# A change to a kernel

A Trainium2 kernel in Tile for eight cores. Each change is traced through the code before it is run; then its result is given, and at the end why.

## The inputs

From the reference program:

~~~python
D_MODEL = 1024
BATCH = 1
SEQ = 256
DEPTH = 2
HEAD_DIM = 64
MOBA_HEADS = 8
DSA_HEADS = 8
MOBA_BLOCK = 256
MOBA_TOPK = 3
MOBA_QCHUNK = 32
DSA_TOPK = 256
DSA_QBLOCK = 128
IDX_HEADS = 4
IDX_DIM = 64
REL_BUCKETS = 32
REL_MAX_DIST = 1024
MLA_HEADS = 16
MLA_Q_RANK = 384
MLA_KV_RANK = 256
MLA_NOPE = 64
MLA_ROPE = 32
MLA_V = 64
MLA_QK = MLA_NOPE + MLA_ROPE
MLA_QBLOCK = 128
ROPE_BASE = 10000.0
D_FF_DENSE = 2816
N_EXPERTS = 8
TOP_K = 2
D_FF_EXPERT = 3584
EPS = 1e-6
EVEN_IN_SIZES = [MOBA_HEADS * HEAD_DIM] * 3 + [DSA_HEADS * HEAD_DIM] * 3 + [IDX_HEADS * IDX_DIM, IDX_DIM, IDX_HEADS]
D_IN_EVEN = sum(EVEN_IN_SIZES)
ODD_IN_SIZES = [MLA_Q_RANK, MLA_KV_RANK, MLA_ROPE]
D_IN_ODD = sum(ODD_IN_SIZES)
kernel_name = "hybrid_moba_dsa_mla_moe"
_drawn_inputs = setup_float32
def setup_float32(seed: int = 0) -> dict:
    key = jax.random.key(0)
    ks = iter(jax.random.split(key, 40))
    f32 = jnp.float32
    def w(shape, fan_in):
        return jax.random.normal(next(ks), shape, f32) * (fan_in ** -0.5)
    def gain(shape):
        return 1.0 + 0.1 * jax.random.normal(next(ks), shape, f32)
    NE = (DEPTH + 1) // 2
    NO = DEPTH // 2
    return {
        "x": jax.random.normal(next(ks), (BATCH, SEQ, D_MODEL), f32),
        "rel_bias": 0.5 * jax.random.normal(next(ks), (REL_BUCKETS, MOBA_HEADS + DSA_HEADS), f32),
        "mix_norm_e": gain((NE, D_MODEL)),
        "w_in_e": w((NE, D_MODEL, D_IN_EVEN), D_MODEL),
        "moba_q_norm": gain((NE, HEAD_DIM)),
        "moba_k_norm": gain((NE, HEAD_DIM)),
        "dsa_q_norm": gain((NE, HEAD_DIM)),
        "dsa_k_norm": gain((NE, HEAD_DIM)),
        "w_out_e": w((NE, (MOBA_HEADS + DSA_HEADS) * HEAD_DIM, D_MODEL), (MOBA_HEADS + DSA_HEADS) * HEAD_DIM),
        "ffn_norm_e": gain((NE, D_MODEL)),
        "w_gate_e": w((NE, D_MODEL, D_FF_DENSE), D_MODEL),
        "w_up_e": w((NE, D_MODEL, D_FF_DENSE), D_MODEL),
        "w_down_e": w((NE, D_FF_DENSE, D_MODEL), D_FF_DENSE),
        "mix_norm_o": gain((NO, D_MODEL)),
        "w_in_o": w((NO, D_MODEL, D_IN_ODD), D_MODEL),
        "q_a_norm": gain((NO, MLA_Q_RANK)),
        "kv_a_norm": gain((NO, MLA_KV_RANK)),
        "w_uq": w((NO, MLA_Q_RANK, MLA_HEADS * MLA_QK), MLA_Q_RANK),
        "w_ukv": w((NO, MLA_KV_RANK, MLA_HEADS * (MLA_NOPE + MLA_V)), MLA_KV_RANK),
        "mla_q_norm": gain((NO, MLA_QK)),
        "mla_k_norm": gain((NO, MLA_QK)),
        "w_out_o": w((NO, MLA_HEADS * MLA_V, D_MODEL), MLA_HEADS * MLA_V),
        "ffn_norm_o": gain((NO, D_MODEL)),
        "w_router": w((NO, D_MODEL, N_EXPERTS), D_MODEL),
        "b_router": 0.01 * jax.random.normal(next(ks), (NO, N_EXPERTS), f32),
        "w_gate_o": w((NO, N_EXPERTS, D_MODEL, D_FF_EXPERT), D_MODEL),
        "w_up_o": w((NO, N_EXPERTS, D_MODEL, D_FF_EXPERT), D_MODEL),
        "w_down_o": w((NO, N_EXPERTS, D_FF_EXPERT, D_MODEL), D_FF_EXPERT),
    }
def setup_float32(seed=0):
    import zlib
    import numpy as np
    out = dict(_drawn_inputs(seed))
    spreads = {}
    factors = {}
    for name, (base, spread) in spreads.items():
        noise = np.random.default_rng([zlib.crc32(name.encode()), seed]).standard_normal(out[name].shape)
        drawn = base * np.exp(spread * noise) if base else spread * noise
        out[name] = __import__('jax').numpy.asarray(drawn.astype(out[name].dtype))
    for name, factor in factors.items():
        out[name] = (out[name] * factor).astype(out[name].dtype)
    return out
def setup_inputs():
    return {k: jnp.asarray(v).astype(jnp.bfloat16) for k, v in setup_float32(0).items()}
~~~

## The kernel

This version passes the check below. Parts that the changes do not touch are left out, as marked.

~~~python
import math
import ml_dtypes
import numpy as np
import concourse.bass as bass
import concourse.tile as tile
from concourse import mybir
BF = mybir.dt.bfloat16
F32 = mybir.dt.float32
AF = mybir.ActivationFunctionType
ALU = mybir.AluOpType
AX = mybir.AxisListType
EPS = 1e-6
NEG = -30000.0
GROUPS = [list(range(8))]
CORES = ("core_a", "core_b", "hbm")
def input_shard_spec():
    return {
        "w_gate_e": (None, None, CORES),
        "w_up_e": (None, None, CORES),
        "w_down_e": (None, CORES, None),
        "w_uq": (None, None, CORES),
        "w_ukv": (None, None, CORES),
        "w_gate_o": (None, CORES, None, None),
        "w_up_o": (None, CORES, None, None),
        "w_down_o": (None, CORES, None, None),
    }
def _bucket(d):
    n = np.maximum(d, 0)
    nf = np.maximum(n, 1).astype(np.float32)
    large = 16 + (np.log(nf / np.float32(16)) / np.float32(math.log(64)) * 16).astype(np.int32)
    return np.where(n < 16, n, np.minimum(large, 31))
def _consts():
    i = np.arange(128)
    ident = np.eye(128)
    anti = np.eye(128)[::-1]
    tri = (i[:, None] < i[None, :]).astype(float)
    ones = np.ones((128, 128))
    causal = np.where(i[None, :] > i[:, None], NEG, 0.0)
    bd = np.zeros((128, 128))
    bd[:64, :64] = 1 / 64
    bd[64:, 64:] = 1 / 64
    cb = np.concatenate([ident, anti, tri, ones, causal, bd], 1).astype(ml_dtypes.bfloat16)
    tok = (np.arange(2)[:, None, None] * 128 + np.arange(16)[None, :, None] + np.arange(8)[None, None, :] * 16).reshape(32, 8)
    ct = np.where(np.arange(256)[None, None, :] > tok[:, :, None], -1e30, 0.0).reshape(32, 2048).astype(ml_dtypes.bfloat16)
    iota1 = np.tile(np.arange(1, 257)[None], (128, 1))
    freqs = np.float32(10000.0) ** (-np.arange(16, dtype=np.float32) / 16)
    pos = np.arange(256, dtype=np.float32)
    ang = (pos[:, None] * freqs).astype(np.float32)
    c, s = np.cos(ang), np.sin(ang)
# ... lines 50 to 55 left out
    sel = np.tile(np.eye(32), (4, 1))
# ... lines 57 to 62 left out
def kernel(tc, ins, outs):
    nc = tc.nc
    V, S, G, T, SY = nc.vector, nc.scalar, nc.gpsimd, nc.tensor, nc.sync
# ... lines 66 to 71 left out
    u_dram = nc.dram_tensor("u_scratch", [2, 384], BF)
    with (
        tc.tile_pool(name="big", bufs=18) as big,
        tc.tile_pool(name="keep", bufs=1) as keep,
        tc.tile_pool(name="psum", bufs=8, space=bass.MemoryType.PSUM) as psp,
    ):
        wk0_cm = tc.tile_pool(name="wa", bufs=1)
# ... lines 79 to 83 left out
        def W(name):
            return big.tile([128, 4096], BF, tag="w", name=name)
        def P1(name, dt=F32):
            return psp.tile([128, 512 if dt == F32 else 1024], dt, tag="b", name=name)
        def mm(o, l, r, first, last):
            return T.matmul(o, l, r, start=first, stop=last)
        a1 = W("a1")
# ... lines 91 to 98 left out
        cb = keep.tile([128, 768], BF, name="cb")
        S.dma_start(out=cb[:], in_=cb_d[:])
        for t in range(2):
            SY.dma_start(out=x_sb[:, t, :], in_=x_src[t * 128:(t + 1) * 128, :])
        rb = wk0.tile([33, 2], BF, name="rb")
        rb_src = ins["rel_bias"].rearrange("b (g h) -> b g h", g=2)
        oh = wk0.tile([33, 384], BF, name="oh")
        V.memset(rb[:], 1.0)
        cf = keep.tile([128, 736], F32, name="cf")
        grow = wk0.tile([64, 128], BF, name="grow")
        V.memset(grow[:], 0.0)
        grow0 = wk0.tile([8, 128], BF, name="grow0")
        S.dma_start(out=grow0[:], in_=ins["mix_norm_e"][0].rearrange("(k p) -> k p", p=128))
        S.dma_start(out=oh[:], in_=oh_d[:])
        grow1 = wk0.tile([2, 128], BF, name="grow1")
        for i, (a, b) in enumerate((("moba_q_norm", "dsa_q_norm"), ("moba_k_norm", "dsa_k_norm"))):
            G.dma_start(out=grow1[i:i + 1, 0:64], in_=ins[a][0:1, :])
            G.dma_start(out=grow1[i:i + 1, 64:128], in_=ins[b][0:1, :])
        G.dma_start(out=cf[:], in_=cf_d[:])
        ident, anti, tri, ones, causal, bd64 = (cb[:, i * 128:(i + 1) * 128] for i in range(6))
        identf = cf[:, 0:128]
        iota1 = cf[:, 128:384]
        csT = cf[:, 384:640]
        dup = cf[:, 640:704]
        sel4 = cf[:, 704:736]
        wi_t = W("wi")
        wi = wi_t[:, 0:2592].rearrange("p (k c) -> p k c", k=8)
        w_in = ins["w_in_e"][0].rearrange("(k p) c -> p k c", p=128)
        for g in range(2):
            SY.dma_start(out=rb[0:32, g:g + 1], in_=rb_src[:, g, bass.ds(pid, 1)])
        SY.dma_start(out=wi, in_=w_in[:, :, 3072:3396])
# ... lines 130 to 138 left out
        ctab = wk0.tile([32, 256], BF, name="ctab")
        SY.dma_start(out=ctab[:], in_=ct_d[:, bass.ds(pid * 256, 256)])
# ... lines 141 to 146 left out
        xo = keep.tile([32, 1024], BF, name="xo", tag="sh2k")
        SY.dma_start(out=xo[:], in_=x_src[bass.ds(pid * 32, 32), :])
# ... lines 149 to 154 left out
        wr = keep.tile([128, 8, 8], BF, name="wr")
        G.dma_start(out=wr[:], in_=ins["w_router"][0].rearrange("(k p) e -> p k e", p=128))
        br = keep.tile([32, 8], BF, name="br")
        G.dma_start(out=br[:], in_=ins["b_router"][0:1, :].broadcast_to([32, 8]))
        def after(dma, name):
            tc.add_manual_dep(dma.ins, name, mybir.DependencyInfo(mybir.DependencyClass.Sync, mybir.DependencyReason.DATA), reason="weight window")
# ... lines 161 to 163 left out
        mg, mu, md = [], [], []
        chunks = [(l, n_, c) for c in range(7) for l, n_ in ((mg, "mg"), (mu, "mu"))] + [(md, "md", c) for c in range(8)]
        def load_chunks(n, gate=None):
            for i in range(n):
                lst, nm, c = chunks.pop(0)
                t = W(f"{nm}{c}")
                if nm == "md":
                    v = t[:, 0:3584].rearrange("p (q d) -> p q d", q=14)
                    src_ = wd_src[:, (c % 2) * 14:(c % 2) * 14 + 14, (c // 2) * 256:(c // 2) * 256 + 256]
                else:
                    v = t[:].rearrange("p (k f) -> p k f", k=8)
                    src_ = (wg_src if nm == "mg" else wu_src)[:, :, c * 512:(c + 1) * 512]
                dma = SY.dma_start(out=v, in_=src_)
                if gate is not None:
                    after(dma, gate.ins.name)
                lst.append(v)
        oT_all = keep.tile([128, 8, 32], BF, name="oT_all", tag="oTa")
        h1_all = keep.tile([128, 8, 256], BF, name="h1_all", tag="s4a")
        rs1 = keep.tile([128, 256], BF, name="rs1")
        c_all_t = keep.tile([128, 2048], BF, name="c_all", tag="s4b")
        c_all = c_all_t[:, 0:1536].rearrange("p (m t) -> p m t", m=6)
        hall = keep.tile([128, 2, 1024], BF, name="hall", tag="s4h")
        call = keep.tile([128, 2, 16], BF, name="call")
        zero = keep.tile([128, 128], BF, name="zero")
        G.memset(zero[:], 0.0)
        wk5 = keep.tile([128, 8, 128], BF, name="wk5")
        G.memset(wk5[:, :, 32:64], 0.0)
        wuqx = keep.tile([128, 3, 2, 128], BF, name="wuqx")
        gq96 = keep.tile([128, 1], F32, name="gq96")
        caus2 = keep.tile([128, 128], BF, name="caus2")
        xoT = keep.tile([128, 8, 32], F32, name="xoT", tag="rA")
        def exchange(o, i, kind, pattern, stream, **sizes):
            kw = {kind: pattern}
            if sizes:
                kw["sizes"] = sizes
            if kind == "reduce":
                kw["op"] = ALU.add
            tcx = tc.collective(
                replica_groups=GROUPS, shared_outs=[o], shared_ins=[i] if kind == "reduce" else [], sems=1, stream=stream)
            with tcx as cc:
                (recv,) = cc.sems
                inc = cc.remote_dma_broadcast_einops(o, i, remote_sem=recv, **kw)
                cc.wait_inc(recv, inc, acquire=[o], acquire_for_writing=[i] if kind == "reduce" else [])
        if True:
            wk = wk0
            zz = wk.tile([128, 256], BF, name="zz")
# ... lines 210 to 215 left out
            gT0 = wk.tile([128, 8], F32, name="gT0")
            V.tensor_copy(out=gT0[:], in_=pg0[:, 0:8])
            ssx = wk.tile([128, 2], F32, name="ssx")
            junk = a3[:, 0:1024]
            junk2 = a3[:, 1024:2048]
            epst = keep.tile([128, 1], F32, name="epst")
# ... lines 222 to 233 left out
            u_sb = wk.tile([2, 384], BF, name="u_sb")
            S.activation(u_sb[:], pu[0:2, 0:384], AF.Copy)
            SY.dma_start(out=u_dram[:], in_=u_sb[:])
            hank = wk.tile([128, 2, 256], BF, name="hank")
# ... lines 238 to 242 left out
            ho = wk.tile([128, 2, 8, 32], BF, name="ho")
# ... lines 244 to 246 left out
            lnx = wk.tile([128, 2], F32, name="lnx")
            rsx = wk.tile([128, 2], F32, name="rsx")
            S.activation(lnx[:], ssx[:], AF.Ln, bias=epst[:], scale=1.0 / 1024)
            S.activation(rsx[:], lnx[:], AF.Exp, scale=-0.5)
            dg = wk.tile([128, 2, 3, 128], BF, name="dg")
# ... lines 252 to 259 left out
            S.activation(rsrow, prs[0:64, 0:256], AF.Copy)
            pik = P1("pik")
            for hl, hT in ((0, hTh), (1, hTl)):
                for k in range(8):
                    mm(pik[0:64, 0:256], wi[:, k, 256:320], hT[:, k, :], hl == 0 and k == 0, hl == 1 and k == 7)
            piq = P1("piq")
            for h in range(4):
                for hl in range(2):
                    for k in range(8):
                        mm(piq[0:64, h * 32:(h + 1) * 32], wi[:, k, h * 64:(h + 1) * 64], ho[:, hl, k, :], hl == 0 and k == 0, hl == 1 and k == 7)
            piw = P1("piw")
            for h in range(4):
                for hl in range(2):
                    for k in range(8):
                        mm(piw[h * 32:(h + 1) * 32, 0:1], ho[:, hl, k, :], wi[:, k, 320 + h:321 + h], hl == 0 and k == 0, hl == 1 and k == 7)
            ikf = wi_t[0:64, 3584:4096].bitcast(F32)
            ikh = wk.tile([64, 256], BF, name="ikh")
            ikl = wk.tile([64, 256], BF, name="ikl")
            V.tensor_tensor(ikf, pik[0:64, 0:256], rsrow, ALU.mult)
            S.activation(ikh[:], ikf, AF.Copy)
            V.tensor_tensor(ikl[:], ikf, ikh[:], ALU.subtract)
            iqh = wk.tile([64, 128], BF, name="iqh")
            iql = wk.tile([64, 128], BF, name="iql")
            S.activation(iqh[:], piq[0:64, 0:128], AF.Copy)
            V.tensor_tensor(iql[:], piq[0:64, 0:128], iqh[:], ALU.subtract)
            iw = wk.tile([128, 1], F32, name="iw")
            V.tensor_copy(out=iw[:], in_=piw[:, 0:1])
            psx = P1("psx")
            mm(psx[:, 0:256], iqh[:], ikh[:], True, False)
            mm(psx[:, 0:256], iql[:], ikh[:], False, False)
            mm(psx[:, 0:256], iqh[:], ikl[:], False, True)
            rl = wk.tile([128, 256], F32, name="rl")
            V.tensor_scalar(rl[:], psx[:, 0:256], 0.0, iw[:], ALU.max, ALU.mult)
            psm = P1("psm")
            mm(psm[0:32, 0:256], sel4, rl[:], True, False)
            mm(psm[0:32, 0:256], ident[0:32, 0:32], ctab[:], False, True)
            sc = [wk.tile([32, 256], F32, name=f"sc{i}") for i in range(2)]
            m8 = wk.tile([32, 8], F32, name="m8")
# ... lines 298 to 302 left out
            mown = wk.tile([32, 256], BF, name="mown")
            mask_i = V.tensor_scalar(mown[:], src_, -2e38, NEG, ALU.is_ge, ALU.mult)
            tc.keep_in_program_order(mask_i)
            maskb = wk.tile([128, 2, 256], BF, name="maskb")
            exchange(maskb[:], mown[:], "repeat", "R (j u) f -> S (R u) j f", "xm", j=2)
            def load_rows(src, name, n):
                t = W(name)
                v = t[:, 0:n * src.shape[-1]].rearrange("p (k c) -> p k c", k=n)
                return t, v
# ... lines 312 to 340 left out
            gT1 = wk.tile([128, 2], F32, name="gT1")
            S.activation(gT1[:], pg1[:, 0:2], AF.Copy)
            gq8 = wk.tile([128, 1], F32, name="gq8")
            G.tensor_scalar(gq8[:], gT1[:, 0:1], 0.125, None, ALU.mult)
            vee = wk.tile([128, 2], F32, name="vee")
# ... lines 346 to 361 left out
            lnq = wk.tile([128, 512], F32, name="lnq")
# ... lines 363 to 375 left out
            v_sb = wk.tile([128, 2, 128], BF, name="v_sb")
# ... lines 377 to 380 left out
            gT = keep.tile([128, 64], F32, name="gT")
# ... lines 382 to 391 left out
            after(SY.dma_start(out=wo_v[0][:, 0:2], in_=src_o[:, 0:2, :]), mask_i.ins.name)
            def load_woo(g_i):
                after(SY.dma_start(out=wo_v[0][:, 2:4], in_=src_o[:, 2:4, :]), g_i.ins.name)
                after(SY.dma_start(out=wo_v[1], in_=src_o[:, 4:8, :]), g_i.ins.name)
            pl_dst = keep.tile([128, 256], BF, name="oTp", tag="oTsend")
            def attention(pool, heads, oTp, tag, rq=None):
                po = P1("po" + tag)
                segs = [[P1(f"pl{tag}{hi}{t}")[:, 0:128 * (t + 1)] for t in range(2)] for hi in range(2)]
                nmx = pool.tile([128, 2, 2], F32, name=f"nmx{tag}")
                sm = pool.tile([128, 2, 2], F32, name=f"sm{tag}")
                rc = pool.tile([128, 2, 2], F32, name=f"rc{tag}")
                pfs = [wuu_t[:, 1088 + hi * 768:1856 + hi * 768].bitcast(F32) if tag == "o" else a3[:, 2048 + hi * 768:2816 + hi * 768].bitcast(F32) for hi in range(2)]
                pbs = [pool.tile([128, 384], BF, name=f"pb{tag}{hi}") for hi in range(2)]
                for hi, (q, k, extra, vf) in enumerate(heads):
                    for t in range(2):
                        ex = extra(t)
                        mm(segs[hi][t], q[:, t * 128:(t + 1) * 128], k[:, 0:128 * (t + 1)], True, not ex)
                        for i, (l, r_, c0) in enumerate(ex):
                            mm(segs[hi][t][:, c0:], l, r_, False, i == len(ex) - 1)
                for t in range(2):
                    for hi in range(2):
                        V.tensor_reduce(nmx[:, hi, t:t + 1], segs[hi][t], AX.X, ALU.max, negate=True)
                        if rq is not None:
                            r1 = rq[:, hi * 2 + t:hi * 2 + t + 1]
                            V.tensor_tensor(nmx[:, hi, t:t + 1], nmx[:, hi, t:t + 1], r1, ALU.mult)
                        kw = {} if rq is None else {"scale": r1}
                        cs_ = slice(t * 128, t * 128 + 128 * (t + 1))
                        S.activation(pfs[hi][:, cs_], segs[hi][t], AF.Exp, bias=nmx[:, hi, t:t + 1], accum_out=sm[:, hi, t:t + 1], **kw)
                for t in range(2):
                    for hi in range(2):
                        cs_ = slice(t * 128, t * 128 + 128 * (t + 1))
                        V.reciprocal(rc[:, hi, t:t + 1], sm[:, hi, t:t + 1])
                        V.tensor_scalar(pbs[hi][:, cs_], pfs[hi][:, cs_], rc[:, hi, t:t + 1], None, ALU.mult)
                pts = []
                for hi in range(2):
                    ptp = P1(f"pt{tag}{hi}", BF)
                    for i in range(3):
                        T.transpose(ptp[:, i * 128:(i + 1) * 128], pbs[hi][:, i * 128:(i + 1) * 128], ident)
                    pts.append(ptp)
                for hi, (q, k, extra, vf) in enumerate(heads):
                    pt = pool.tile([128, 384], BF, name=f"ptb{tag}{hi}")
                    if hi == 0:
                        S.activation(pt[:], pts[hi][:, 0:384], AF.Copy)
                    else:
# ... lines 436 to 441 left out
                    if hi == 1:
                        if tag == "o":
                            load_chunks(2, i_)
                        else:
                            load_woo(i_)
            def ex_m(t):
                return [(anti, hank[:, 0, 128 - t * 128:256], 0)]
            def ex_d(t):
                return [(anti, hank[:, 1, 128 - t * 128:256], 0), (ident, maskb[:, t, 0:128 * (t + 1)], 0)]
            attention(wk, [
# ... lines 452 to 456 left out
        def out_proj(wk, o_all, wts, resT, name):
            pw = P1("pw" + name)
            for m in range(8):
                for k in range(8):
                    mm(pw[:, m * 32:(m + 1) * 32], wts[k][:, m * 128:(m + 1) * 128], o_all[:, k, :], k == 0, k == 7)
            xn = keep.tile([128, 8, 32], F32, name="xn" + name, tag="rB")
            V.tensor_tensor(xn[:], pw[:, 0:256].rearrange("p (k t) -> p k t", k=8), resT, ALU.add)
            return xn
        def rms_T(wk, xn, gname, name):
            sq = wk.tile([128, 8, 32], BF, name="sq" + name)
# ... lines 467 to 474 left out
            xg = wk.tile([128, 8, 32], F32, name="xg" + name)
            g0 = gcol[gname]
            V.tensor_tensor(xg[:], xn[:], gT[:, g0:g0 + 8].unsqueeze(2).broadcast_to([128, 8, 32]), ALU.mult)
            ve = wk.tile([128, 32], F32, name="ve" + name)
            rs = wk.tile([128, 32], F32, name="rs" + name)
# ... lines 480 to 482 left out
        with tc.tile_pool(name="wb", bufs=1) as wk:
# ... lines 484 to 491 left out
            h1 = wk.tile([128, 8, 32], BF, name="h1")
# ... lines 493 to 497 left out
            act = wk.tile([128, 3, 256], BF, name="act")
            for f in range(3):
# ... lines 500 to 504 left out
                sg = wk.tile([128, 256], F32, name=f"sg{f}")
# ... lines 506 to 511 left out
            ysb = wk.tile([128, 8, 8, 32], BF, name="ysb")
# ... lines 513 to 526 left out
            gd = wk.tile([128, 2, 32], BF, name="gd")
            S.activation(gd[:, 0, :], ysb[:, 7, 7, :], AF.Copy)
            i_ = V.tensor_copy(out=gd[:, 1, :], in_=gd[:, 0, :])
            load_chunks(2, i_)
            exchange(rs1[:], ysb[:].rearrange("p s m t -> p s (m t)"), "reduce", "R p S f -> S p f", "x2")
        with tc.tile_pool(name="wc", bufs=1) as wk:
            x2 = keep.tile([128, 8, 32], F32, name="x2", tag="rA")
            V.tensor_tensor(x2[:], x1[:], rs1[:].rearrange("p (k t) -> p k t", k=8), ALU.add)
            g0 = gcol["mix_norm_o"]
            h2 = wk.tile([128, 8, 32], BF, name="h2")
            V.tensor_tensor(h2[:], x2[:], gT[:, g0:g0 + 8].unsqueeze(2).broadcast_to([128, 8, 32]), ALU.mult)
            sq2 = wk.tile([128, 8, 32], BF, name="sq2")
            S.activation(sq2[:], x2[:], AF.Square)
# ... lines 540 to 547 left out
            ve2 = wk.tile([128, 32], F32, name="ve2")
            rs2_ = wk.tile([128, 32], F32, name="rs2_")
            S.activation(ve2[:], pss2[:, 0:32], AF.Ln, bias=epst[:], scale=1.0 / 1024)
            S.activation(rs2_[:], ve2[:], AF.Exp, scale=-0.5)
            vep = wk.tile([128, 32], F32, name="vep")
            V.tensor_scalar(vep[:], pss2[:, 0:32], EPS / 1024, EPS * EPS, ALU.mult, ALU.add)
            csq = wk.tile([128, 5, 32], BF, name="csq")
# ... lines 555 to 560 left out
            c_my = wk.tile([128, 6, 32], BF, name="c_my")
            V.memset(c_my[:, 5, :], 0.0)
            z5 = wk.tile([128, 32], F32, name="z5")
# ... lines 564 to 569 left out
            cg_ = wk.tile([128, 5, 32], F32, name="cg_")
            g0 = gcol["q_a_norm"]
            V.tensor_tensor(cg_[:], pcv[:, 0:5, :], gT[:, g0:g0 + 5].unsqueeze(2).broadcast_to([128, 5, 32]), ALU.mult)
            lnc = wk.tile([128, 2, 32], F32, name="lnc")
            rsc = wk.tile([128, 2, 32], F32, name="rsc")
# ... lines 575 to 594 left out
            sqk = wk.tile([64, 2, 256], BF, name="sqk_o")
            sqq = wk.tile([96, 512], BF, name="sqq_o")
            sqp = wk.tile([32, 256], BF, name="sqp_o")
            rk = wk.tile([128, 2, 256], F32, name="rk")
            kt = wk.tile([128, 2, 256], BF, name="kt")
# ... lines 600 to 605 left out
            zq = wk.tile([128, 2, 256], BF, name="zq")
# ... lines 607 to 618 left out
            rq = wk.tile([128, 4], F32, name="rq")
# ... lines 620 to 627 left out
            vb = wk.tile([128, 2, 128], BF, name="vb")
            S.activation(vb[:], pvv, AF.Copy)
            def ex_c(t):
                return [(ident, caus2[:], 128 * t)]
            oT2_all = keep.tile([128, 8, 32], BF, name="oT2_all", tag="oTa")
            oT2 = keep.tile([128, 256], BF, name="oT2", tag="oTsend")
# ... lines 634 to 637 left out
        wd_cm = tc.tile_pool(name="wd", bufs=1)
        wk = wd_cm.__enter__()
        if True:
            xe_t = wk.tile([128, 4096], BF, name="xe")
            G.memset(xe_t[:, 2048:4096], 0.0)
            sgs = [wk.tile([128, 256], F32, name=f"msg{i}") for i in range(2)]
# ... lines 644 to 648 left out
            sq3 = wk.tile([128, 8, 32], BF, name="sq3")
            S.activation(sq3[:], x3[:], AF.Square)
            xgh = wk.tile([128, 8, 32], BF, name="xgh")
            xgf = wk.tile([128, 8, 32], F32, name="xgf")
            xgl = wk.tile([128, 8, 32], BF, name="xgl")
# ... lines 654 to 666 left out
            hmy = wk.tile([32, 1024], BF, name="hmy")
            ln3 = wk.tile([32, 1], F32, name="ln3")
            rs3 = wk.tile([32, 1], F32, name="rs3")
            S.activation(ln3[:], pss3[0:32, 0:1], AF.Ln, bias=epst[0:32], scale=1.0 / 1024)
            S.activation(rs3[:], ln3[:], AF.Exp, scale=-0.5)
            lm = wk.tile([32, 16], F32, name="lm")
# ... lines 673 to 675 left out
            nm1 = wk.tile([32, 1], F32, name="nm1")
            V.tensor_scalar(nm1[:], mx8[:, 0:1], -1.0, None, ALU.mult)
            em = wk.tile([32, 16], F32, name="em")
            em_i = S.activation(em[:], lm[:], AF.Exp, bias=nm1[:])
            tc.keep_in_program_order(em_i)
            S.activation(hmy[:, 0:512], pht[0:32, 0:512], AF.Copy, scale=rs3[:])
            V.tensor_scalar(hmy[:, 512:1024], pht[0:32, 512:1024], rs3[:], None, ALU.mult)
            exchange(hall[:], hmy[:], "repeat", "R (j u) f -> S (R u) j f", "x5", j=2)
            e2 = wk.tile([32, 1], F32, name="e2")
            V.tensor_scalar(e2[:], em[:, 9:10], 1.0, None, ALU.add)
            V.reciprocal(e2[:], e2[:])
            sel = wk.tile([32, 8], F32, name="sel")
            V.scalar_tensor_tensor(sel[:], lg, mx8[:, 1:2], em[:, 0:8], ALU.is_ge, ALU.mult)
            cmy = wk.tile([32, 16], BF, name="cmy")
            V.tensor_scalar(cmy[:, 0:8], sel[:], e2[:], None, ALU.mult)
            i_ = V.scalar_tensor_tensor(cmy[:, 8:16], sel[:], e2[:], cmy[:, 0:8], ALU.mult, ALU.subtract)
            exchange(call[:], cmy[:], "repeat", "R (j u) f -> S (R u) j f", "x5b", j=2)
            load_chunks(len(chunks), i_)
            pz3 = P1("pz3")
            for i in range(13):
                mm(pz3[:, 0:256], ones, xgl[:].rearrange("p k t -> p (k t)"), True, True)
            pgus = [P1(f"mgu{i}") for i in range(3)]
            for pgu in pgus:
                mm(pgu[:], zero[:], cb[:, 0:512], True, True)
        if True:
            silu_i = S.preload_act_table(AF.Silu)
            after(silu_i, em_i.ins.name)
            tc.keep_in_program_order(silu_i)
            x3tm = keep.tile([128, 256], F32, name="x3tm", tag="rA")
            cg = wk.tile([128, 2], F32, name="cg")
            V.tensor_tensor(cg[:].unsqueeze(2), call[:, :, bass.ds(pid_v, 1)], call[:, :, bass.ds(pid_v + 8, 1)], ALU.add)
            mk = wk.tile([128, 2], BF, name="mk")
            V.tensor_scalar(mk[:], cg[:], 0.0, None, ALU.is_gt)
# ... lines 709 to 711 left out
            cnt = wk.tile([128, 1], mybir.dt.int32, name="cnt")
# ... lines 713 to 717 left out
            posm = wk.tile([128, 2], F32, name="posm")
            V.scalar_tensor_tensor(posm[:], pps[:, 0:2], 1.0, mk[:], ALU.add, ALU.mult)
            pm = wk.tile([128, 2, 256], BF, name="pm")
            pmg = wk.tile([128, 2, 256], BF, name="pmg")
            pgt = wk.tile([128, 2, 256], BF, name="pgt")
            xe = xe_t[:, 0:2048].rearrange("p (k s) -> p k s", k=8)
            yT = xe_t[:, 2048:4096].rearrange("p (m s) -> p m s", m=8)
            ac = wk.tile([128, 28, 256], BF, name="ac")
            ys = [wk.tile([128, 2, 256], BF, name=f"ys{i}") for i in range(2)]
            pieces = ((0, 2), (2, 1), (3, 1))
            part = [keep.tile([128, n_, 2, 256], BF, name=f"part{i}", tag=("s4a", "s4b", "hmy2")[i]) for i, (q0, n_) in enumerate(pieces)]
            for j in range(2):
                V.tensor_scalar(pm[:, j, :], iota1, posm[:, j:j + 1], None, ALU.is_equal)
            rs2 = keep.tile([128, 256], BF, name="rs2", tag="sh2k")
            fin = wk.tile([128, 256], BF, name="fin")
            fall = keep.tile([128, 2, 1024], BF, name="fall", tag="s4h")
            def reduce_in(i):
                q0, nq = pieces[i]
                r = slice(q0 * 32, (q0 + nq) * 32)
                exchange(rs2[r], part[i][:], "reduce", "R (S u) q j d -> S (q j u) d", f"x6{i}", j=2, q=nq)
            def send_out(i):
                q0, nq = pieces[i]
                r = slice(q0 * 32, (q0 + nq) * 32)
                c = slice(q0 * 256, (q0 + nq) * 256)
                V.tensor_tensor(fin[r], rs2[r], x3tm[r], ALU.add)
                for q in range(q0, q0 + nq):
                    exchange(fall[:, :, q * 256:(q + 1) * 256], fin[q * 32:(q + 1) * 32], "repeat", "R (u j) d -> S (R u) j d", f"x7{q}", j=2)
                (S if i == 1 else SY).dma_start(out=out[0][:, c].rearrange("(p j) d -> p j d", j=2), in_=fall[:, :, c])
            def gather(hs, dyn):
                for h in hs:
                    pxe = P1(f"pxe{h}")
                    pxev = pxe[:].rearrange("p (k s) -> p k s", k=2)
                    for k in range(2):
                        kk = h * 2 + k
                        for j in range(2):
                            mm(dyn(T, pxev[:, k, :]), hall[:, j, kk * 128:(kk + 1) * 128], dyn(T, pm[:, j, :]), j == 0, j == 1)
                    if h % 2 == 0:
                        S.activation(dyn(S, xe[:, h * 2:h * 2 + 2, :], 1), dyn(S, pxev, 1), AF.Copy)
                    else:
                        V.tensor_copy(out=dyn(V, xe[:, h * 2:h * 2 + 2, :], 1), in_=dyn(V, pxev, 1))
            ET = mybir.EngineType
            with tc.manual_schedule(engines={ET.PE, ET.Activation, ET.DVE}):
# ... lines 760 to 764 left out
                for e in (T, S, V):
                    r1, r4 = e.shape_register(0), e.shape_register(1)
                    e.move_shape([r1, r4], [[(1, nv)], [(1, nv), (256, 2)]])
                    regs[e] = (r1, r4)
                def dyn(e, ap, which=0):
                    return ap.shape_from_register(regs[e][which])
                gather((2, 3), dyn)
                for f in range(28):
# ... lines 773 to 778 left out
                    S.activation(dyn(S, sg[:]), dyn(S, pgu[:, 0:256]), AF.Silu)
                    V.tensor_tensor(ac[:, f, :], sg[:], pgu[:, 256:512], ALU.mult)
                    if f == 1:
                        for j in range(2):
                            V.tensor_scalar(pmg[:, j, :], iota1, posm[:, j:j + 1], cg[:, j:j + 1], ALU.is_equal, ALU.mult)
                    if f == 8:
                        p3 = P1("p3")
                        for k in range(8):
                            T.transpose(p3[(k // 2) * 32:(k // 2) * 32 + 32, (k % 2) * 128:(k % 2 + 1) * 128], x3[:, k, :], identf)
                        V.tensor_copy(out=x3tm[:], in_=p3[:, 0:256])
                    if f == 4:
                        ppt = P1("ppt", BF)
                        for c_ in range(2):
                            for j in range(2):
                                T.transpose(ppt[:, c_ * 256 + j * 128:c_ * 256 + (j + 1) * 128], pmg[:, j, c_ * 128:(c_ + 1) * 128], ident)
                        V.tensor_copy(out=pgt[:], in_=ppt[:, 0:512].rearrange("p (c t) -> p c t", c=2))
                pys = {}
                def down(q, m):
                    pys[q] = P1(f"mpy{q}{m}")
                    for f in range(28):
                        mm(dyn(T, pys[q][:, 0:256]), md[q * 2 + f // 14][:, f % 14, m * 128:(m + 1) * 128], dyn(T, ac[:, f, :]), f == 0, f == 27)
                    src_, dst_ = pys[q][:, 0:256], yT[:, q * 2 + m, :]
                    if m == 0:
                        S.activation(dyn(S, dst_), dyn(S, src_), AF.Copy)
                    else:
                        V.tensor_copy(out=dyn(V, dst_), in_=dyn(V, src_))
                def turn(q):
                    pt_ = P1(f"pyt{q}", BF)
                    for c_ in range(2):
                        for m in range(2):
                            T.transpose(pt_[:, c_ * 256 + m * 128:c_ * 256 + (m + 1) * 128], yT[:, q * 2 + m, c_ * 128:(c_ + 1) * 128], ident)
                    S.activation(ys[q % 2][:], pt_[:, 0:512].rearrange("p (c d) -> p c d", c=2), AF.Copy)
                def scatter(q):
                    pp = [P1(f"pp{q}{j}") for j in range(2)]
                    for j in range(2):
                        for c_ in range(2):
                            mm(pp[j][:, 0:256], pgt[:, c_, j * 128:(j + 1) * 128], ys[q % 2][:, c_, :], c_ == 0, c_ == 1)
                    pi = max(0, q - 1)
                    dst_ = part[pi][:, q - pieces[pi][0], :, :]
                    S.activation(dst_[:, 0, :], pp[0][:, 0:256], AF.Copy)
                    V.tensor_copy(out=dst_[:, 1, :], in_=pp[1][:, 0:256])
                for q in range(4):
                    down(q, 0)
                    if q:
                        turn(q - 1)
                    down(q, 1)
                    if q:
                        scatter(q - 1)
                    if q >= 2:
                        reduce_in(q - 2)
                turn(3)
                send_out(0)
                scatter(3)
                reduce_in(2)
                send_out(1)
                send_out(2)
        wd_cm.__exit__(None, None, None)
~~~

## The check

Each version is built for the chip and then run in the instruction-level simulator with its race detector on. The run must end, and the outputs must be finite and agree with the reference within bounds. A version can fail by a data race, a semaphore race, a deadlock, NaN or inf, wrong values, a read of memory that it has not written, or a refusal by the build. The simulator fills memory that was never written with NaN and refuses most reads of bytes that still belong to an earlier tile. Tile gives a tile its slot at its first write; tiles of one tag take their slots in the order in which the code first writes them, while other ready work may be reordered; a deadlock over slots is found when the kernel is built.

## Change 1, to the kernel above

~~~diff
--- before.py
+++ after.py
@@ -39,7 +39,8 @@
     bd = np.zeros((128, 128))
     bd[:64, :64] = 1 / 64
     bd[64:, 64:] = 1 / 64
-    cb = np.concatenate([ident, anti, tri, ones, causal, bd], 1).astype(ml_dtypes.bfloat16)
+    selu = np.tile(np.eye(16), (8, 1))
+    cb = np.concatenate([ident, anti, tri, ones, causal, bd, selu], 1).astype(ml_dtypes.bfloat16)
     tok = (np.arange(2)[:, None, None] * 128 + np.arange(16)[None, :, None] + np.arange(8)[None, None, :] * 16).reshape(32, 8)
     ct = np.where(np.arange(256)[None, None, :] > tok[:, :, None], -1e30, 0.0).reshape(32, 2048).astype(ml_dtypes.bfloat16)
     iota1 = np.tile(np.arange(1, 257)[None], (128, 1))
@@ -96,7 +97,7 @@
         V.memset(a2[:, 0:1], 0.0)
         V.memset(a3[:, 0:1], 0.0)
         x_src = ins["x"][0]
-        cb = keep.tile([128, 768], BF, name="cb")
+        cb = keep.tile([128, 784], BF, name="cb")
         S.dma_start(out=cb[:], in_=cb_d[:])
         for t in range(2):
             SY.dma_start(out=x_sb[:, t, :], in_=x_src[t * 128:(t + 1) * 128, :])
@@ -116,6 +117,7 @@
             G.dma_start(out=grow1[i:i + 1, 64:128], in_=ins[b][0:1, :])
         G.dma_start(out=cf[:], in_=cf_d[:])
         ident, anti, tri, ones, causal, bd64 = (cb[:, i * 128:(i + 1) * 128] for i in range(6))
+        selu = cb[:, 768:784]
         identf = cf[:, 0:128]
         iota1 = cf[:, 128:384]
         csT = cf[:, 384:640]
@@ -179,7 +181,6 @@
                 lst.append(v)
         oT_all = keep.tile([128, 8, 32], BF, name="oT_all", tag="oTa")
         h1_all = keep.tile([128, 8, 256], BF, name="h1_all", tag="s4a")
-        rs1 = keep.tile([128, 256], BF, name="rs1")
         c_all_t = keep.tile([128, 2048], BF, name="c_all", tag="s4b")
         c_all = c_all_t[:, 0:1536].rearrange("p (m t) -> p m t", m=6)
         hall = keep.tile([128, 2, 1024], BF, name="hall", tag="s4h")
@@ -263,10 +264,10 @@
                 for k in range(8):
                     mm(pik[0:64, 0:256], wi[:, k, 256:320], hT[:, k, :], hl == 0 and k == 0, hl == 1 and k == 7)
             piq = P1("piq")
+            piqv = piq[0:64, 0:256].rearrange("p (h a t) -> p h a t", h=4, a=2)
             for h in range(4):
-                for hl in range(2):
-                    for k in range(8):
-                        mm(piq[0:64, h * 32:(h + 1) * 32], wi[:, k, h * 64:(h + 1) * 64], ho[:, hl, k, :], hl == 0 and k == 0, hl == 1 and k == 7)
+                for k in range(8):
+                    mm(piqv[:, h], wi[:, k, h * 64:(h + 1) * 64], ho[:, :, k, :], k == 0, k == 7)
             piw = P1("piw")
             for h in range(4):
                 for hl in range(2):
@@ -275,19 +276,27 @@
             ikf = wi_t[0:64, 3584:4096].bitcast(F32)
             ikh = wk.tile([64, 256], BF, name="ikh")
             ikl = wk.tile([64, 256], BF, name="ikl")
+            V.tensor_tensor(ikh[:], pik[0:64, 0:256], rsrow, ALU.mult)
             V.tensor_tensor(ikf, pik[0:64, 0:256], rsrow, ALU.mult)
-            S.activation(ikh[:], ikf, AF.Copy)
             V.tensor_tensor(ikl[:], ikf, ikh[:], ALU.subtract)
+            iqa = wk.tile([64, 4, 32], F32, name="iqa")
+            S.activation(iqa[:], piqv[:, :, 0, :], AF.Copy)
+            iqf = wk.tile([64, 4, 32], F32, name="iqf")
             iqh = wk.tile([64, 128], BF, name="iqh")
             iql = wk.tile([64, 128], BF, name="iql")
-            S.activation(iqh[:], piq[0:64, 0:128], AF.Copy)
-            V.tensor_tensor(iql[:], piq[0:64, 0:128], iqh[:], ALU.subtract)
+            iqhv = iqh[:].rearrange("p (h t) -> p h t", h=4)
+            V.tensor_tensor(iqhv, piqv[:, :, 1, :], iqa[:], ALU.add)
+            V.tensor_tensor(iqf[:], piqv[:, :, 1, :], iqa[:], ALU.add)
+            V.tensor_tensor(iql[:].rearrange("p (h t) -> p h t", h=4), iqf[:], iqhv, ALU.subtract)
             iw = wk.tile([128, 1], F32, name="iw")
             V.tensor_copy(out=iw[:], in_=piw[:, 0:1])
             psx = P1("psx")
             mm(psx[:, 0:256], iqh[:], ikh[:], True, False)
             mm(psx[:, 0:256], iql[:], ikh[:], False, False)
             mm(psx[:, 0:256], iqh[:], ikl[:], False, True)
+            pzs = P1("pzs")
+            for i in range(4):
+                mm(pzs[:, 0:256], iqh[:], ikl[:], True, True)
             rl = wk.tile([128, 256], F32, name="rl")
             V.tensor_scalar(rl[:], psx[:, 0:256], 0.0, iw[:], ALU.max, ALU.mult)
             psm = P1("psm")
@@ -407,7 +416,9 @@
                         ex = extra(t)
                         mm(segs[hi][t], q[:, t * 128:(t + 1) * 128], k[:, 0:128 * (t + 1)], True, not ex)
                         for i, (l, r_, c0) in enumerate(ex):
-                            mm(segs[hi][t][:, c0:], l, r_, False, i == len(ex) - 1)
+                            e_i = mm(segs[hi][t][:, c0:], l, r_, False, i == len(ex) - 1)
+                        if tag == "e" and hi == 1:
+                            tc.keep_in_program_order(e_i)
                 for t in range(2):
                     for hi in range(2):
                         V.tensor_reduce(nmx[:, hi, t:t + 1], segs[hi][t], AX.X, ALU.max, negate=True)
@@ -426,7 +437,9 @@
                 for hi in range(2):
                     ptp = P1(f"pt{tag}{hi}", BF)
                     for i in range(3):
-                        T.transpose(ptp[:, i * 128:(i + 1) * 128], pbs[hi][:, i * 128:(i + 1) * 128], ident)
+                        t_i = T.transpose(ptp[:, i * 128:(i + 1) * 128], pbs[hi][:, i * 128:(i + 1) * 128], ident)
+                        if tag == "e":
+                            tc.keep_in_program_order(t_i)
                     pts.append(ptp)
                 for hi, (q, k, extra, vf) in enumerate(heads):
                     pt = pool.tile([128, 384], BF, name=f"ptb{tag}{hi}")
@@ -459,6 +472,10 @@
             for m in range(8):
                 for k in range(8):
                     mm(pw[:, m * 32:(m + 1) * 32], wts[k][:, m * 128:(m + 1) * 128], o_all[:, k, :], k == 0, k == 7)
+            if name == "1":
+                pz_ = P1("pz0")
+                for i in range(5):
+                    mm(pz_[:, 0:256], ones, o_all[:].rearrange("p k t -> p (k t)"), True, True)
             xn = keep.tile([128, 8, 32], F32, name="xn" + name, tag="rB")
             V.tensor_tensor(xn[:], pw[:, 0:256].rearrange("p (k t) -> p k t", k=8), resT, ALU.add)
             return xn
@@ -528,10 +545,17 @@
             S.activation(gd[:, 0, :], ysb[:, 7, 7, :], AF.Copy)
             i_ = V.tensor_copy(out=gd[:, 1, :], in_=gd[:, 0, :])
             load_chunks(2, i_)
-            exchange(rs1[:], ysb[:].rearrange("p s m t -> p s (m t)"), "reduce", "R p S f -> S p f", "x2")
+            xr = keep.tile([128, 8, 256], BF, name="xr", tag="s4h")
+            exchange(xr[:], ysb[:].rearrange("p s m t -> p s (m t)"), "rearrange", "R p S f -> S p R f", "x2")
+            pz_ = P1("pzy")
+            for i in range(13):
+                mm(pz_[:, 0:256], ones, ysb[:, 7].rearrange("p m t -> p (m t)"), True, True)
         with tc.tile_pool(name="wc", bufs=1) as wk:
             x2 = keep.tile([128, 8, 32], F32, name="x2", tag="rA")
-            V.tensor_tensor(x2[:], x1[:], rs1[:].rearrange("p (k t) -> p k t", k=8), ALU.add)
+            px2 = P1("px2")
+            for r in range(8):
+                mm(px2[:, 0:256], ident, xr[:, r, :], r == 0, r == 7)
+            V.tensor_tensor(x2[:], x1[:], px2[:, 0:256].rearrange("p (k t) -> p k t", k=8), ALU.add)
             g0 = gcol["mix_norm_o"]
             h2 = wk.tile([128, 8, 32], BF, name="h2")
             V.tensor_tensor(h2[:], x2[:], gT[:, g0:g0 + 8].unsqueeze(2).broadcast_to([128, 8, 32]), ALU.mult)
@@ -680,7 +704,7 @@
             tc.keep_in_program_order(em_i)
             S.activation(hmy[:, 0:512], pht[0:32, 0:512], AF.Copy, scale=rs3[:])
             V.tensor_scalar(hmy[:, 512:1024], pht[0:32, 512:1024], rs3[:], None, ALU.mult)
-            exchange(hall[:], hmy[:], "repeat", "R (j u) f -> S (R u) j f", "x5", j=2)
+            exchange(hall[:], hmy[:], "repeat", "R (u j) f -> S (R u) j f", "x5", j=2)
             e2 = wk.tile([32, 1], F32, name="e2")
             V.tensor_scalar(e2[:], em[:, 9:10], 1.0, None, ALU.add)
             V.reciprocal(e2[:], e2[:])
@@ -689,10 +713,19 @@
             cmy = wk.tile([32, 16], BF, name="cmy")
             V.tensor_scalar(cmy[:, 0:8], sel[:], e2[:], None, ALU.mult)
             i_ = V.scalar_tensor_tensor(cmy[:, 8:16], sel[:], e2[:], cmy[:, 0:8], ALU.mult, ALU.subtract)
-            exchange(call[:], cmy[:], "repeat", "R (j u) f -> S (R u) j f", "x5b", j=2)
+            exchange(call[:], cmy[:], "repeat", "R (u j) f -> S (R u) j f", "x5b", j=2)
             load_chunks(len(chunks), i_)
+            x3tm = W("x3tm")[0:16, :].bitcast(F32).rearrange("p (j d) -> p j d", j=2)
+            xch = W("xch")
+            x3v = x3[:].rearrange("p k (u j) -> p j k u", j=2)
+            for j in range(2):
+                for kk in range(2):
+                    p3 = P1(f"p3{j}{kk}")
+                    for k in range(4):
+                        T.transpose(p3[0:16, k * 128:(k + 1) * 128], x3v[:, j, kk * 4 + k, :], identf)
+                    S.activation(x3tm[:, j, kk * 512:(kk + 1) * 512], p3[0:16, :], AF.Copy)
             pz3 = P1("pz3")
-            for i in range(13):
+            for i in range(4):
                 mm(pz3[:, 0:256], ones, xgl[:].rearrange("p k t -> p (k t)"), True, True)
             pgus = [P1(f"mgu{i}") for i in range(3)]
             for pgu in pgus:
@@ -701,7 +734,6 @@
             silu_i = S.preload_act_table(AF.Silu)
             after(silu_i, em_i.ins.name)
             tc.keep_in_program_order(silu_i)
-            x3tm = keep.tile([128, 256], F32, name="x3tm", tag="rA")
             cg = wk.tile([128, 2], F32, name="cg")
             V.tensor_tensor(cg[:].unsqueeze(2), call[:, :, bass.ds(pid_v, 1)], call[:, :, bass.ds(pid_v + 8, 1)], ALU.add)
             mk = wk.tile([128, 2], BF, name="mk")
@@ -723,26 +755,29 @@
             xe = xe_t[:, 0:2048].rearrange("p (k s) -> p k s", k=8)
             yT = xe_t[:, 2048:4096].rearrange("p (m s) -> p m s", m=8)
             ac = wk.tile([128, 28, 256], BF, name="ac")
-            ys = [wk.tile([128, 2, 256], BF, name=f"ys{i}") for i in range(2)]
-            pieces = ((0, 2), (2, 1), (3, 1))
-            part = [keep.tile([128, n_, 2, 256], BF, name=f"part{i}", tag=("s4a", "s4b", "hmy2")[i]) for i, (q0, n_) in enumerate(pieces)]
+            ys = [wk.tile([128, 2, 128], BF, name=f"ys{i}") for i in range(2)]
+            pieces = ((0, 4), (4, 2), (6, 1), (7, 1))
+            part = [keep.tile([128, 2, n_ * 128], BF, name=f"part{i}", tag=("s4a", "s4b", "hmy2", "hmy3")[i]) for i, (u0, n_) in enumerate(pieces)]
             for j in range(2):
                 V.tensor_scalar(pm[:, j, :], iota1, posm[:, j:j + 1], None, ALU.is_equal)
-            rs2 = keep.tile([128, 256], BF, name="rs2", tag="sh2k")
-            fin = wk.tile([128, 256], BF, name="fin")
+            rcv = [xch[:, u0 * 256:(u0 + n_) * 256].rearrange("p (j d) -> p j d", j=2) for u0, n_ in pieces]
+            fin = [xch[0:16, 2048 + u0 * 256:2048 + (u0 + n_) * 256].rearrange("p (j d) -> p j d", j=2) for u0, n_ in pieces]
             fall = keep.tile([128, 2, 1024], BF, name="fall", tag="s4h")
             def reduce_in(i):
-                q0, nq = pieces[i]
-                r = slice(q0 * 32, (q0 + nq) * 32)
-                exchange(rs2[r], part[i][:], "reduce", "R (S u) q j d -> S (q j u) d", f"x6{i}", j=2, q=nq)
+                exchange(rcv[i].rearrange("p j d -> p (j d)"), part[i][:].rearrange("p j d -> p (j d)"),
+                         "rearrange", "R (S u) f -> S (R u) f", f"x6{i}", u=16)
             def send_out(i):
-                q0, nq = pieces[i]
-                r = slice(q0 * 32, (q0 + nq) * 32)
-                c = slice(q0 * 256, (q0 + nq) * 256)
-                V.tensor_tensor(fin[r], rs2[r], x3tm[r], ALU.add)
-                for q in range(q0, q0 + nq):
-                    exchange(fall[:, :, q * 256:(q + 1) * 256], fin[q * 32:(q + 1) * 32], "repeat", "R (u j) d -> S (R u) j d", f"x7{q}", j=2)
-                (S if i == 1 else SY).dma_start(out=out[0][:, c].rearrange("(p j) d -> p j d", j=2), in_=fall[:, :, c])
+                u0, n_ = pieces[i]
+                c = slice(u0 * 128, (u0 + n_) * 128)
+                nj = 2 if n_ > 2 else 1
+                for a in range(nj):
+                    js = slice(a, a + 1) if nj == 2 else slice(0, 2)
+                    pr = P1(f"pr{i}{a}")
+                    prv = pr[0:16, 0:n_ * 256 // nj].rearrange("p (j d) -> p j d", d=n_ * 128)
+                    mm(prv, selu, rcv[i][:, js, :], True, True)
+                    V.tensor_tensor(fin[i][:, js, :], prv, x3tm[:, js, c], ALU.add)
+                exchange(fall[:, :, c], fin[i], "repeat", "R u j d -> S (R u) j d", f"x7{i}")
+                (S if i == 2 else SY).dma_start(out=out[0][:, c].rearrange("(p j) d -> p j d", j=2), in_=fall[:, :, c])
             def gather(hs, dyn):
                 for h in hs:
                     pxe = P1(f"pxe{h}")
@@ -781,55 +816,44 @@
                     if f == 1:
                         for j in range(2):
                             V.tensor_scalar(pmg[:, j, :], iota1, posm[:, j:j + 1], cg[:, j:j + 1], ALU.is_equal, ALU.mult)
-                    if f == 8:
-                        p3 = P1("p3")
-                        for k in range(8):
-                            T.transpose(p3[(k // 2) * 32:(k // 2) * 32 + 32, (k % 2) * 128:(k % 2 + 1) * 128], x3[:, k, :], identf)
-                        V.tensor_copy(out=x3tm[:], in_=p3[:, 0:256])
                     if f == 4:
                         ppt = P1("ppt", BF)
                         for c_ in range(2):
                             for j in range(2):
                                 T.transpose(ppt[:, c_ * 256 + j * 128:c_ * 256 + (j + 1) * 128], pmg[:, j, c_ * 128:(c_ + 1) * 128], ident)
                         V.tensor_copy(out=pgt[:], in_=ppt[:, 0:512].rearrange("p (c t) -> p c t", c=2))
-                pys = {}
-                def down(q, m):
-                    pys[q] = P1(f"mpy{q}{m}")
+                def down(u):
+                    py = P1(f"mpy{u}")
                     for f in range(28):
-                        mm(dyn(T, pys[q][:, 0:256]), md[q * 2 + f // 14][:, f % 14, m * 128:(m + 1) * 128], dyn(T, ac[:, f, :]), f == 0, f == 27)
-                    src_, dst_ = pys[q][:, 0:256], yT[:, q * 2 + m, :]
-                    if m == 0:
-                        S.activation(dyn(S, dst_), dyn(S, src_), AF.Copy)
-                    else:
-                        V.tensor_copy(out=dyn(V, dst_), in_=dyn(V, src_))
-                def turn(q):
-                    pt_ = P1(f"pyt{q}", BF)
+                        mm(dyn(T, py[:, 0:256]), md[(u // 2) * 2 + f // 14][:, f % 14, (u % 2) * 128:(u % 2) * 128 + 128], dyn(T, ac[:, f, :]), f == 0, f == 27)
+                    V.tensor_copy(out=dyn(V, yT[:, u, :]), in_=dyn(V, py[:, 0:256]))
+                def turn(u):
+                    pt_ = P1(f"pyt{u}", BF)
                     for c_ in range(2):
-                        for m in range(2):
-                            T.transpose(pt_[:, c_ * 256 + m * 128:c_ * 256 + (m + 1) * 128], yT[:, q * 2 + m, c_ * 128:(c_ + 1) * 128], ident)
-                    S.activation(ys[q % 2][:], pt_[:, 0:512].rearrange("p (c d) -> p c d", c=2), AF.Copy)
-                def scatter(q):
-                    pp = [P1(f"pp{q}{j}") for j in range(2)]
+                        T.transpose(pt_[:, c_ * 128:(c_ + 1) * 128], yT[:, u, c_ * 128:(c_ + 1) * 128], ident)
+                    S.activation(ys[u % 2][:], pt_[:, 0:256].rearrange("p (c d) -> p c d", c=2), AF.Copy)
+                def scatter(u):
+                    pp = P1(f"pp{u}")
                     for j in range(2):
                         for c_ in range(2):
-                            mm(pp[j][:, 0:256], pgt[:, c_, j * 128:(j + 1) * 128], ys[q % 2][:, c_, :], c_ == 0, c_ == 1)
-                    pi = max(0, q - 1)
-                    dst_ = part[pi][:, q - pieces[pi][0], :, :]
-                    S.activation(dst_[:, 0, :], pp[0][:, 0:256], AF.Copy)
-                    V.tensor_copy(out=dst_[:, 1, :], in_=pp[1][:, 0:256])
-                for q in range(4):
-                    down(q, 0)
-                    if q:
-                        turn(q - 1)
-                    down(q, 1)
-                    if q:
-                        scatter(q - 1)
-                    if q >= 2:
-                        reduce_in(q - 2)
-                turn(3)
-                send_out(0)
-                scatter(3)
-                reduce_in(2)
+                            mm(pp[:, j * 128:(j + 1) * 128], pgt[:, c_, j * 128:(j + 1) * 128], ys[u % 2][:, c_, :], c_ == 0, c_ == 1)
+                    pi = [i for i, (u0, n_) in enumerate(pieces) if u0 <= u][-1]
+                    d0 = (u - pieces[pi][0]) * 128
+                    S.activation(part[pi][:, :, d0:d0 + 128], pp[:, 0:256].rearrange("p (j d) -> p j d", j=2), AF.Copy)
+                    if u + 1 == sum(pieces[pi]):
+                        reduce_in(pi)
+                for u in range(8):
+                    down(u)
+                    if u:
+                        turn(u - 1)
+                    if u > 1:
+                        scatter(u - 2)
+                    if u == 7:
+                        send_out(0)
+                scatter(6)
+                turn(7)
                 send_out(1)
+                scatter(7)
                 send_out(2)
+                send_out(3)
         wd_cm.__exit__(None, None, None)
~~~

### Trace

1. Hunks in order.
 - `cb` grows from 768 to 784 columns; `selu = cb[:, 768:784]`.
 - `rs1` is removed.
 - `piq` now keeps the high and low halves in separate columns; `iqa` and `iqf` are new (512 B each); `ikh` is written directly by VectorE; `pzs` is a dummy bank.
 - Order pins are added on `e_i` and `t_i`; `pz0` and `pzy` are dummies.
 - x2 becomes a rearrange into `xr` (tag `s4h`) plus eight identity matmuls into `px2`.
 - x5 and x5b change from `(j u)` to `(u j)`.
 - `x3tm` and `xch` move to `W`, tag `w` of `big`, 18 slots. Four `p3` banks come before `pz3`, and the `f == 8` transposes go.
 - The tail works in eight units and four pieces, with tag `hmy3`, `rcv`, `fin` and `pr` banks.

2. `selu`. `np.tile(np.eye(16), (8, 1))` is [128,16], so row R*16+u has its one in column u. `mm(prv, selu, rcv...)` therefore sums over the eight senders R. The concatenation gives 6*128+16 = 784, equal to the tile. The declaration of `cb_d` is left out.

3. `piq`. `piqv[:, h]` is [64,2,32] and `ho[:, :, k, :]` is [128,2,32], so N = 64 and columns h*64 to h*64+63. Does the start of group h=1 harm h=0? The PSUM page of the Trainium skill says the flag clears bits, not data. Group 0 has had its k=7 matmul by then, so its sums stay. `iqhv` and `iqf` each read one PSUM operand and one SBUF operand, all from partition 0. `iqa` is written first by `S.activation(iqa[:], piqv[:, :, 0, :], AF.Copy)`. The low part is `iqf - iqhv`, the right residue.

4. Pins and dummies. Both `ex_m` and `ex_d` return a non-empty list, so `e_i` is bound. `pzs`, `pz0`, `pzy` write with start true, read written tiles and are never read; each bank is free after its last matmul.

5. x2. `ysb` viewed as [p, S, f] with `"R p S f -> S p R f"` gives [128, 8, 256], the shape of `xr`. Matmuls r=0..7 with `ident` sum the ranks in fp32, and `x1 + px2` has one PSUM input. Does `xr` collide with `hall`, whose `tile()` call is earlier? Slots go by first write: `xr` at x2, `hall` at x5, `fall` at x7. The `xr` reads end at r=7, well before x5. All three are 4096 B. Whether the left-out lines use kind "rearrange" already is not visible.

6. Token order. With `(u j)`, `hall[R*16+u, j]` holds token R*32+2u+j = 2p+j. `call` uses the same order. The output view `"(p j) d -> p j d"` also gives 2p+j. `x3v[:, j, k, u]` is token 2u+j of the own 32, so `x3tm[u, j, d]` agrees with `fin`. The order of slots inside an expert changes, but gather and scatter use the same `posm`.

7. Tail, by hand. u=0: `down(0)`. u=1: `down(1)`, `turn(0)` into `ys[0]`. u=2: `turn(1)` into `ys[1]`, then `scatter(0)` reads `ys[0]`. u=5: `scatter(3)`, 3+1 = 4, `reduce_in(0)`. u=7: `turn(6)`, `scatter(5)`, `reduce_in(1)`, `send_out(0)`. Then `scatter(6)` reads `ys[0]`, `reduce_in(2)`; `turn(7)`; `scatter(7)`, `reduce_in(3)`. Every `ys` half is read before it is replaced. Piece 0 has two matmuls of 512 columns; piece 1 one of 2*256; pieces 2 and 3 one of 2*128. All fit a 512-column bank. `rcv` covers `xch` columns 0 to 2047 and `fin` 2048 to 4095, disjoint.

8. Space. placeholder The totals cannot be formed from the printed lines; the growth is small.

9. Slots of tag `w`. Do `x3tm` and `xch` find slots? The list `chunks` has 7*2 + 8 = 22 entries in the order mg0, mu0, ..., mg6, mu6, md0, ..., md7. `load_chunks(len(chunks), i_)` writes what remains, and only after it comes `x3tm = W("x3tm")`. So `x3tm` is the 23rd and `xch` the 24th tile counted from mg0, on 18 slots. Even with every other `w` tile released, md4 to md7 must take slots of mg0, mu0, mg1, mu1. Each mg or mu chunk has 512 columns, four trips of `for f in range(28)`, so these are free after f=3 and f=7. The tag order puts `x3tm` behind md7, so its slot is mg2's or mu2's, free after f=11 at the earliest.

10. Who writes `x3tm` first? `S.activation(x3tm[:, j, kk * 512:(kk + 1) * 512], p3[0:16, :], AF.Copy)`, on ScalarE, ahead in code of `silu_i = S.preload_act_table(AF.Silu)`, which has `tc.keep_in_program_order(silu_i)`. The f loop's Silu activations follow inside `tc.manual_schedule(engines={ET.PE, ET.Activation, ET.DVE})`. Trips 3 and later reuse the three `pgus`, which are free only once ScalarE has run the Silu of the earlier trip. So matmuls of f=11 need ScalarE past f=8.

11. The cycle: the copy into `x3tm` needs a slot from trip f=11; trip f=11 needs the Silu activations; these, if the manual block ties them to it, stand behind `silu_i`; and `silu_i`, if it keeps its place, stands behind the copy. Could the copy float past? Ready work may be reordered, but the pin asks that `silu_i` stay in program order, and ScalarE is a manually ordered engine in the block. The old code had no such tie: its `x3tm` was in `keep` under `rA` and was written at f=8 inside the loop.

12. Banks, if the copy did float. Four `p3` banks stay held, plus three `pgus`, 7 of 8. One bank is left for `pxe2`, `pxe3` and `ppt`, each released by its copy before the next. That alone would not close a cycle in the printed lines; lines 709 to 717 and 760 to 764 are left out.

13. `xch` is first written by exchange x6, in code after the f loop; it likely adds no cycle.

14. Weighing. Arithmetic, shapes and token order hold. The one strong fault is the slot of `x3tm`: 24 tiles on 18 slots, with a pre-loop ScalarE write depending on releases inside the loop. It closes into a cycle if the pin on `silu_i` and the manual block hold earlier ScalarE work in place, as their names say; their exact meaning is not printed. The forecast is a deadlock over slots found at build.

Verdict before the run: it deadlocks (chance of passing: 36 in 100).

### Result

The version passed the check.

## Why change 1 passed

A near version was refused by the build:

~~~text
ValueError: Not enough space for pool "wd" with 40.9375 kb per partition, max_allocated=0 in MemoryType.SB. There was 28.90625 kb per partition left
Pool allocated at kernel.py:732
~~~

From that version to this one:

~~~diff
--- before.py
+++ after.py
@@ -716,5 +716,6 @@
             exchange(call[:], cmy[:], "repeat", "R (u j) f -> S (R u) j f", "x5b", j=2)
             load_chunks(len(chunks), i_)
-            x3tm = keep.tile([16, 2, 1024], F32, name="x3tm")
+            x3tm = W("x3tm")[0:16, :].bitcast(F32).rearrange("p (j d) -> p j d", j=2)
+            xch = W("xch")
             x3v = x3[:].rearrange("p k (u j) -> p j k u", j=2)
             for j in range(2):
@@ -760,9 +761,9 @@
             for j in range(2):
                 V.tensor_scalar(pm[:, j, :], iota1, posm[:, j:j + 1], None, ALU.is_equal)
-            rcv = [wk.tile([128, 2, n_ * 128], BF, name=f"rcv{i}") for i, (u0, n_) in enumerate(pieces)]
-            fin = [wk.tile([16, 2, n_ * 128], BF, name=f"fin{i}") for i, (u0, n_) in enumerate(pieces)]
+            rcv = [xch[:, u0 * 256:(u0 + n_) * 256].rearrange("p (j d) -> p j d", j=2) for u0, n_ in pieces]
+            fin = [xch[0:16, 2048 + u0 * 256:2048 + (u0 + n_) * 256].rearrange("p (j d) -> p j d", j=2) for u0, n_ in pieces]
             fall = keep.tile([128, 2, 1024], BF, name="fall", tag="s4h")
             def reduce_in(i):
-                exchange(rcv[i][:].rearrange("p j d -> p (j d)"), part[i][:].rearrange("p j d -> p (j d)"),
+                exchange(rcv[i].rearrange("p j d -> p (j d)"), part[i][:].rearrange("p j d -> p (j d)"),
                          "rearrange", "R (S u) f -> S (R u) f", f"x6{i}", u=16)
             def send_out(i):
@@ -776,5 +777,5 @@
                     mm(prv, selu, rcv[i][:, js, :], True, True)
                     V.tensor_tensor(fin[i][:, js, :], prv, x3tm[:, js, c], ALU.add)
-                exchange(fall[:, :, c], fin[i][:], "repeat", "R u j d -> S (R u) j d", f"x7{i}")
+                exchange(fall[:, :, c], fin[i], "repeat", "R u j d -> S (R u) j d", f"x7{i}")
                 (S if i == 2 else SY).dma_start(out=out[0][:, c].rearrange("(p j) d -> p j d", j=2), in_=fall[:, :, c])
             def gather(hs, dyn):
~~~

The space in `wd` is the place that could break most easily. The near version's message says the pool needs 40.9375 KiB with 28.90625 KiB left, 12.03125 KiB short. There `x3tm` took 2*1024*4 B = 8 KiB of `keep`. The `rcv` tiles together and the `fin` tiles together took 4 KiB each of `wd`. `x3tm` and `fin` count in full because 16-partition tiles reserve their bytes on all partitions. `W("x3tm")` and `W("xch")` put these 16 KiB into tag `w`, whose 18 slots of 8 KiB are already reserved. By that sum `wd` needs 32.9375 KiB with 36.90625 KiB left, a margin of 3.96875 KiB. The deciding rule, a pool must fit what is left, comes from the message.

Slots were the second risk: 22 chunks and two more tiles on 18 slots. By the stated first-write order, the copies into `x3tm` likely wait for mg2 or mu2, inside the f loop, and run after Silu activations. The pass then implies that `silu_i`, written outside the manual block, did not hold the loop's Silu activations behind the copies. Four `p3` banks, three `pgus` and one spare make eight. The first reader of `x3tm` is `send_out(0)`, at u == 7, so a late copy is enough. `xch` is first written by the x6 exchange, in code after the loop.

On a chip. No chip run of this version is shown, and a pass in the simulator leaves that open.

The trace in hindsight. Step 11 went wrong. It took the manual block as holding the loop's Silu activations behind `silu_i`, which is written outside that block. The check's text says other ready work may be reordered, and the loop's Silu activations carry no pin to `silu_i`. Step 11 asked whether the copy could float and answered without a printed rule. Step 12 had already counted that the floated case fits in 4+3+1 banks. Step 14 let the unproved meaning of the pin and the manual block decide.

Step 8 closed the space with the remark that the growth is small. It passed over the placement of `x3tm`, `rcv` and `fin`, which is where the near version broke. It also missed that `wd` shrinks: `ys` by 1024 B and `fin` by 512 B. The slot count of step 9 agrees with the printed lines.

To carry over. When new buffers go into an already reserved slot tag, add up what they would have cost their pools; when their first write must wait for a slot, call it a deadlock only if a data dependency or a printed rule keeps that unpinned write ahead of the work that frees the slot, or if the tiles held while it waits leave that work no bank or slot, as step 12 counted.
